# A change to a kernel

A Trainium2 kernel in raw Bass. Each change is traced through the code before it is run; then its result is given, and at the end why.

## The inputs

From the reference program:

~~~python
D_MODEL = 2048
BATCH = 1
SEQ = 256
DEPTH = 1
H_A = 8
DQK_A = 128
DV_A = 256
D_A = H_A * DV_A
QK_A = H_A * DQK_A
CHUNK = 64
CONV_K = 4
H_B = 16
D_NOPE = 128
D_ROPE = 64
D_HQK = D_NOPE + D_ROPE
D_VB = 128
D_B = H_B * D_VB
Q_LORA = 512
KV_LORA = 512
Q_BLOCK = 128
ROPE_THETA = 10000.0
EPS = 1e-6
NEG_INF = -1e30
SPLIT_SIZES = (QK_A, QK_A, D_A, D_A, H_A, H_A, D_A, Q_LORA, KV_LORA, D_ROPE, D_B, D_MODEL, D_MODEL)
N_IN = sum(SPLIT_SIZES)
MIX_WIDTH = D_MODEL
FOURIER_WIDTH = MIX_WIDTH // 2
N_FOURIER_GROUPS = 4
FOURIER_GROUP_DIM = FOURIER_WIDTH // N_FOURIER_GROUPS
ATTN_WIDTH = MIX_WIDTH - FOURIER_WIDTH
HEAD_DIM = 128
N_HEADS = ATTN_WIDTH // HEAD_DIM
WINDOW_DILATIONS = ((128, 1), (512, 4), (2048, 16))
D_FF = 4 * D_MODEL
IN_WIDTH = FOURIER_WIDTH + 3 * ATTN_WIDTH
RMS_EPS = 1e-6
_drawn_inputs = setup_inputs
def setup_inputs(seed=0):
    out = dict(first_inputs(seed))
    for name, value in second_inputs(seed + 1).items():
        if name != "x":
            out[name + "_2"] = value
    return out
def setup_inputs(seed=0):
    import zlib
    import numpy as np
    out = dict(_drawn_inputs(seed))
    spreads = {}
    factors = {'norm_g': 6.729,
     'mlstm_norm_g': 31.607,
     'q_lat_g': 8.0,
     'kv_lat_g': 8.0,
     'q_norm_g': 8.0,
     'k_norm_g': 8.0,
     'norm_mix_g_2': 19.491,
     'norm_mlp_g_2': 19.856,
     'norm_final_g_2': 7.493}
    for name, (base, spread) in spreads.items():
        noise = np.random.default_rng([zlib.crc32(name.encode()), seed]).standard_normal(out[name].shape)
        drawn = base * np.exp(spread * noise) if base else spread * noise
        out[name] = __import__('jax').numpy.asarray(drawn.astype(out[name].dtype))
    for name, factor in factors.items():
        out[name] = (out[name] * factor).astype(out[name].dtype)
    return out
~~~

## The kernel

This version passes the check below. Parts that the changes do not touch are left out, as marked.

~~~python
import concourse.bass as bass
from concourse import mybir
from contextlib import ExitStack, contextmanager
import numpy as np
P = 128
TOK, TT = 256, 2
D = 2048
KT = D // P
CW = 512
H_A, DK_A, DV_A = 8, 128, 256
H_B, D_NOPE, D_ROPE, D_HQK = 16, 128, 64, 192
H_2, HD_2 = 8, 128
LORA = 512
FG, FD = 4, 256
N_COS = FD // 2 + 1
N_SLABS = 4
EPS = 1e-6
BIG = 1e30
PIECE = 2 * CW
RING = 4
NORM_FULL = 8
NORM_LORA = 2
NORM_UP = 4
UP_W = 256
UP_CHUNKS = D // UP_W
UNITS = 1 + 4 * (4 + 4 + 8 + 4 + 2 + 8) + 14 + 4 * (4 + 4 + 4) + 4 * 8 + 4 * 4 + 4 * N_SLABS * 8
STEPS = 8
SUM_AT = (1, 2, 4, 5)
# ... lines 29 to 35 stand in the diff
UNITS_IN = 1 + 4 * 6
PAIRS_IN = 7
GROUPS_IN = (1, 4)
SUM_AT_IN = [(2, 5)] + [(3, 5)] * 4 + [(2, 5)] * 2
ORDER_IN = [(0, 2, 1, 3, 5, 4, 6, 7) if at[0] == 2 else (0, 2, 3, 1, 5, 4, 6, 7) for at in SUM_AT_IN]
def _sum_units():
    units = [UNITS_IN + STEPS * p + i for p in range(PAIRS_IN) for i in SUM_AT_IN[p]]
    units += [f + i for f in UNITS_MID for i in SUM_AT_MID]
    first = [UNITS_MLP + 32 * (q // 2) + 16 + STEPS * (q % 2) for q in range(PAIRS)]
    return units + [f + i for f in first for i in SUM_AT]
SUM_UNITS = _sum_units()
SUMS_IN = 2 * PAIRS_IN
SUMS_MID = PAIRS_MID * len(SUM_AT_MID)
PAIRS_PRE = PAIRS_IN + PAIRS_MID
MS_PRE = len(GROUPS_IN) + SUMS_MID
def _pieces():
    where, first = [], []
    for u in range(UNITS):
        first.append(len(where))
        if u in SUM_UNITS:
            where += [(u, 0, PIECE, False), (u, PIECE, CW, False), (u, 0, PIECE, True), (u, PIECE, PIECE, True)]
        else:
            where += [(u, 0, PIECE, False), (u, PIECE, PIECE, False)]
    return where, first
WHERE, FIRST_PIECE = _pieces()
PIECES = len(WHERE)
DEEP = FIRST_PIECE[UNITS_MLP]
RING_DEEP = RING + 2
def place_of(piece):
    if piece < DEEP:
        return piece % RING
    if piece >= PIECES - RING:
        return piece % RING + RING_DEEP
    n = (piece - DEEP) % RING_DEEP
    return RING + n if n < 2 else (DEEP + n - 2) % RING
CONSTS = {}
PARAMS = {}
def _columns(table, names):
    at = 0
    for name, n in names:
        table[name] = slice(at, at + n)
        at += n
    return at
N_CONSTS = _columns(CONSTS, [("ident", 128), ("attn_mask", 384), ("ml_mask", 256)])
EARLY = {}
N_EARLY = _columns(EARLY, [("tri", 128), ("ones", 128), ("inv_freq", 32)])
N_PARAMS = _columns(PARAMS, [("norm_g", 16), ("ml_g", 16), ("q_lat_g", 4), ("kv_lat_g", 4), ("q_nope_g", 1),
                             ("k_nope_g", 1), ("mix_g", 16), ("mlp_g", 16), ("conv_w", 64), ("gate_b", 16),
                             ("q_rope_g", 64), ("k_rope_g", 64)])
LATENT = ("r0", "v0", "r1", "v1", "k0", "v2", "k1", "v3", "k2", "q0", "k3", "q1", "q2", "q3")
def _latent_groups():
    put = {(c, j): [] for c in range(15) for j in range(8)}
    for c, name in enumerate(LATENT):
        kind, m = name[0], int(name[1])
        later = {"r": (4, 5), "k": (3, 4, 5), "q": (0, 1), "v": ()}[kind]
        for part, n in enumerate(later):
            put[c + 1 + n // 2, n % 2].append((kind, m, part))
    for g, at in enumerate(((8, 0), (9, 0), (13, 0), (13, 1), (14, 0), (14, 1), (14, 3), (14, 4))):
        put[at].append(("a", 0, g))
    return put
LATENT_GROUPS = _latent_groups()
ASIDE = (2, 3, 4)
class Tally:
    def __init__(self):
        self.n, self.reg, self.step = 0, None, 0
    def add(self, k=1):
        self.n += k
    def at(self, ahead=0):
        v = self.n + ahead
        return v if self.reg is None else self.reg * self.step + v
    def cycle(self, period):
        v = self.n // period + 1
        return v if self.reg is None else self.reg * (self.step // period) + v
@contextmanager
def loop(eng, count, steps):
    with eng.Fori(0, count) as i:
        first = {t: t.n for t in steps}
        for t, k in steps.items():
            t.reg, t.step = i, k
        yield i
    for t, k in steps.items():
        assert t.n == first[t] + k, (t.n - first[t], k)
        t.n, t.reg = first[t] + count * k, None
def build(nc, stream, x_in, consts_in, early_in, params_in, pos_in, dft_in, alibi_in, fg_in, wf_in, z_store, ga_store, gb_store,
          out):
    f32, f32r, i32 = mybir.dt.float32, mybir.dt.float32r, mybir.dt.int32
    ALU, ACT, AX = mybir.AluOpType, mybir.ActivationFunctionType, mybir.AxisListType
    MUL, ADD, SUB, MAX, MIN = ALU.mult, ALU.add, ALU.subtract, ALU.max, ALU.min
    ctx = ExitStack()
    with ctx:
        base = 16512
        K = 1024
        def place(name, shape, dt, kb):
            return nc.alloc_sbuf_tensor_at(name, shape, dt, offset=base + int(kb * K))
        raw = place("raw", [P, RING, 2 * PIECE], f32, 0)
        w_hi = place("w_hi", [P, RING, PIECE], f32r, 32)
        w_lo = place("w_lo", [P, RING, PIECE], f32r, 48)
        a_both = place("a_both", [P, KT, 2, TOK], f32r, 64)
        a_hi, a_lo = a_both[:, :, 0, :], a_both[:, :, 1, :]
        nat = place("nat", [P, TT, D], f32, 96)
        qk_t = place("qk_t", [P, 2 * H_A, TOK], f32, 112)
        v_a = place("v_a", [P, TT, H_A, DV_A + 1], f32, 128)
        lat_hi = place("lat_hi", [P, 8, TOK], f32r, 144.25)
        lat_lo = place("lat_lo", [P, 8, TOK], f32r, 152.25)
        z1 = place("z1", [P, TT, D], f32, 160.25)
        z2 = place("z2", [P, TT, D], f32, 176.25)
        scr = place("scr", [P, D], f32, 160.25)
        small = place("small", [P, TOK], f32, 170.25)
        qn_t = place("qn_t", [P, H_B, TOK], f32, 112)
        kn_t = place("kn_t", [P, H_B, TOK], f32, 128)
        yb = place("yb", [P, TT, D], f32, 144.25)
        qr_t = place("qr_t", [P, H_B // 2, TOK], f32, 160.25)
        kr_t = place("kr_t", [P, H_B // 2, TOK], f32, 168.25)
        v_b = place("v_b", [P, TT, D], f32, 176.25)
        xs_hi = place("xs_hi", [P, 2, 4, P], f32r, 144.25)
        xs_lo = place("xs_lo", [P, 2, 4, P], f32r, 148.25)
        joined = place("joined", [P, 4, CW], f32, 152.25)
        w_sum_vo = place("w_sum_vo", [P, 2, 2 * PIECE], f32, 160.25)
        w_sum_z = place("w_sum_z", [P, 2, 2 * PIECE], f32, 176.25)
        x_whole = place("x_whole", [P, CW], f32, 188.25)
        xs = place("xs", [P, 4, P], f32, 190.25)
        ga = place("ga", [P, TT, D], f32, 112)
        gb = place("gb", [P, TT, D], f32, 128)
        x_of = {"r0": place("x_r0", [P, TT, CW], f32, 64), "r1": place("x_r1", [P, TT, CW], f32, 72),
                "k0": place("x_k0", [P, TT, CW], f32, 80), "k2": place("x_k2", [P, TT, CW], f32, 76),
                "q0": place("x_q0", [P, TT, CW], f32, 72), "q1": place("x_q1", [P, TT, CW], f32, 76),
                "q2": place("x_q2", [P, TT, CW], f32, 92), "q3": place("x_q3", [P, TT, CW], f32, 88)}
        roped_of = [place("roped0", [P, TT, CW], f32, 68), place("roped1", [P, TT, CW], f32, 76)]
        shared_of = [place(f"shared{m}", [P, TT, 4 * D_ROPE], f32, kb) for m, kb in enumerate((84, 86, 84, 86))]
        rope_b = place("rope_b", [P, TT, CW], f32, 84)
        sq_odd = place("sq_odd", [P, TT, CW], f32, 88)
        sq_last = place("sq_last", [P, TT, CW], f32, 92)
        cos_g = place("cos_g", [P, TT, D_ROPE], f32, 94)
        sin_g = place("sin_g", [P, TT, D_ROPE], f32, 94.5)
        dft = place("dft", [P, 2, 3 * FD], f32, 112)
        wf = place("wf", [P, FG, 2, FD], f32, 118)
        g_sb = place("g_sb", [P, 2, 2, FD], f32, 126)
        cos_part = place("cos_part", [P, 2, N_COS], f32, 130)
        re_sb = place("re_sb", [P, 2, FD], f32, 134)
        y2 = place("y2", [P, TT, H_2 * HD_2], f32, 136)
        q2_t = place("q2_t", [P, H_2, TOK], f32, 144.25)
        k2_t = place("k2_t", [P, H_2, TOK], f32, 152.25)
        v2 = place("v2", [P, TT, H_2 * HD_2], f32, 160.25)
        uf = place("uf", [P, TT, FG * FD], f32, 168.25)
        alibi = place("alibi", [P, H_2, 2 * TOK], f32, 176.25)
        m_hi = place("m_hi", [P, KT, TOK], f32r, 112)
        m_lo = place("m_lo", [P, KT, TOK], f32r, 128)
        w_sum_mid = place("w_sum_mid", [P, 2, 2 * PIECE], f32, 160.25)
        mid_whole = place("mid_whole", [P, CW], f32, 168.25)
        mid_s = place("mid_s", [P, 4, P], f32, 170.25)
        mid_hi = [place(f"mid_hi{i}", [P, 4, P], f32r, 176.25 + 4 * i) for i in range(len(SUM_AT_MID))]
        mid_lo = [place(f"mid_lo{i}", [P, 4, P], f32r, 178.25 + 4 * i) for i in range(len(SUM_AT_MID))]
        w_hi_end = place("w_hi_end", [P, RING, PIECE], f32r, 64)
        w_lo_end = place("w_lo_end", [P, RING, PIECE], f32r, 80)
        w_hi_deep = place("w_hi_deep", [P, 2, PIECE], f32r, 144.25)
        w_lo_deep = place("w_lo_deep", [P, 2, PIECE], f32r, 152.25)
        ms_at = [160.25 + 4 * i for i in range(3)] + [190.25]
        ms_hi = [place(f"ms_hi{i}", [P, 4, P], f32r, ms_at[i]) for i in range(len(SUM_AT))]
        ms_lo = [place(f"ms_lo{i}", [P, 4, P], f32r, ms_at[i] + 2) for i in range(len(SUM_AT))]
        ms = place("ms", [P, 4, P], f32, 172.25)
        w_sum = place("w_sum", [P, 2, 2 * PIECE], f32, 174.25)
        fg = place("fg", [P, D], f32, 174.25)
        hi_places = [w_hi[:, i, :] for i in range(RING)] + [w_hi_deep[:, i, :] for i in range(2)]
        hi_places += [w_hi_end[:, i, :] for i in range(RING)]
        lo_places = [w_lo[:, i, :] for i in range(RING)] + [w_lo_deep[:, i, :] for i in range(2)]
        lo_places += [w_lo_end[:, i, :] for i in range(RING)]
        e_at = 180.25
        early = place("early", [P, N_EARLY], f32, e_at)
        mrow = place("mrow", [8, 2, P + TOK], f32, e_at + 2)
        sm = place("sm", [P, TT, 80], f32, e_at + 5)
        tmp = place("tmp", [P, TT, 32], f32, e_at + 6)
        f_nat = place("f_nat", [P, TT, 8], f32, e_at + 7)
        lf = place("lf", [P, TT, 8], f32, e_at + 7.25)
        at = 192.25
        cst = place("cst", [P, N_CONSTS], f32, at)
        at += N_CONSTS * 4 / K
        par = place("par", [P, N_PARAMS], f32, at)
        at += N_PARAMS * 4 / K
        at = -(-at * K // 32) * 32 / K
        stg = place("stg", [P, TT, CW], f32, at)
        stg2 = place("stg2", [P, TT, CW], f32, at + 4)
        at += 8
        drain = {2: stg2[:, 1, :], 3: stg[:, 0, :], 0: stg2[:, 0, :], 1: stg[:, 1, :]}
        joined_mid = {0: stg2[:, 0, :], 2: stg2[:, 1, :], 1: stg[:, 0, :], 3: stg[:, 1, :]}
        x_of["k1"] = x_of["k3"] = stg
        squares_of = {"r0": stg2, "r1": sq_odd, "k0": stg2, "k1": sq_odd, "k2": stg2, "q0": sq_odd, "k3": stg2,
                      "q1": sq_odd, "q2": stg2, "q3": sq_last}
        def little(name, shape, dt=f32):
            nonlocal at
            n = 1
            for s in shape[1:]:
                n *= s
            t = place(name, shape, dt, at)
            at += -(-n * 4 // 32) * 32 / K
            return t
        neg_half = little("neg_half", [P, 32])
        pick = little("pick", [P, 8], f32r)
        e_warm = pick[:, 0:1]
        kr = little("kr", [P, TT, 64])
        cos = little("cos", [P, TT, 32])
        sin = little("sin", [P, TT, 32])
        k_even = place("k_even", [P, TOK], f32, at)
        m_parts = little("m_parts", [P, TOK], f32r)
        a_nat = little("a_nat", [P, TT, 8])
        expm = little("expm", [P, TT, 8])
        pos_i = little("pos_i", [P, TT], i32)
        pos_f = little("pos_f", [P, TT])
        ss1 = little("ss1", [P, TT])
        ms1 = little("ms1", [P, TT])
        inv1 = little("inv1", [P, TT])
        ss_l = little("ss_l", [P, 2, TT])
        ms_l = little("ms_l", [P, 2, TT])
        inv_l = little("inv_l", [P, 2, TT])
        ml_ss = little("ml_ss", [P, TT])
        ml_r = little("ml_r", [P, TT])
        ml_t = little("ml_t", [P, TT])
        ml_ms = little("ml_ms", [P, TT])
        ml_f = little("ml_f", [P, TT])
        ss_kr = little("ss_kr", [P, TT])
        ss_q = little("ss_q", [P, TT, H_B])
        ss_qr = little("ss_qr", [P, TT, H_B])
        inv_q = little("inv_q", [P, TT, H_B])
        ss_k = little("ss_k", [P, TT, 4])
        inv_k = little("inv_k", [P, TT, 4])
        nmax = little("nmax", [P, 2, TT])
        nb = little("nb", [P, 2, TT])
        den = little("den", [P, 2, TT])
        rden = little("rden", [P, TT])
        ss2 = little("ss2", [P, TT, 4])
        inv2 = little("inv2", [P, TT])
        inv3 = little("inv3", [P, TT])
        inv3_sq = little("inv3_sq", [P, TT])
        inv3_neg = little("inv3_neg", [P, TT])
        inv4 = little("inv4", [P, TT])
        k_rot = (k_even[:, :], cst[:, CONSTS["ml_mask"]])
        assert base + at * K <= nc.sbuf_usable_end, (at, nc.sbuf_usable_end)
        def psum(name, shape=(P, 512)):
            return ctx.enter_context(nc.psum_tensor(name, list(shape), f32))
        proj_all = psum("proj", (P, 4, 512))
        proj = [proj_all[:, i, :] for i in range(4)]
        tbank = [psum(f"tbank{i}") for i in range(2)]
        bank_a = psum("bank_a")
        bank_b = psum("bank_b")
        parts = (tbank + [bank_a, bank_b], proj)
        parts_in = ([bank_a, bank_b] + tbank, proj)
        x_banks = tbank + [proj[2], proj[3], bank_a, bank_b] + tbank
        ident = cst[:, CONSTS["ident"]]
        def w_sums(i):
            if i < 2 * 5:
                return w_sum_vo[:, i % 2, :]
            if i < SUMS_IN:
                return w_sum_z[:, i % 2, :]
            if i < SUMS_IN + SUMS_MID:
                return w_sum_mid[:, (i - SUMS_IN) % len(SUM_AT_MID) % 2, :]
            return w_sum[:, i % 2, :]
        def par_c(name, i=0):
            s = PARAMS[name]
            return par[:, s.start + i:s.start + i + 1]
        def sem(name):
            return ctx.enter_context(nc.semaphore(name))
        first_half = sem("first_half")
        raw_landed = [sem(f"raw_landed{i}") for i in range(RING)]
        w_rounded = sem("w_rounded")
        w_rest = sem("w_rest")
        w_used = sem("w_used")
        proj_read = sem("proj_read")
        t_done = sem("t_done")
# ... lines 303 to 495 left out
        def _(pe):
# ... lines 497 to 622 left out
            def stg_slot(j, n, by=by_dve, at=(1, 2)):
                if j == 1:
                    pe.wait_ge(staged, n)
                if j in at:
                    group(from_nat(stg, at.index(j)), by)
# ... lines 628 to 767 left out
            def probs_b(h):
                pe.wait_ge(p_ready, h + 1)
                group(lambda b: stg[:, h % 2, b * P:(b + 1) * P], by_act, n=3)
# ... lines 771 to 810 left out
            def pair_mid(m):
# ... lines 812 to 814 left out
                for step in range(STEPS):
                    if step == SUM_AT_MID[0]:
                        pe.wait_ge(proj_read, chunk.at() * 2)
                    if step in SUM_AT_MID:
                        i = SUM_AT_MID.index(step)
                        sum_step(2 * step, whole, mixed, a_hi, a_lo, mid_hi[i], mid_lo[i],
                                 len(GROUPS_IN) + len(SUM_AT_MID) * m + i + 1, i == 0, i == len(SUM_AT_MID) - 1)
# ... lines 822 to 849 left out
            def probs_2(h):
                pe.wait_ge(p_ready, H_B + h + 1)
                group(lambda b: stg[:, h % 2, b * P:(b + 1) * P], by_act)
# ... lines 853 to 1025 left out
        def _(act):
# ... lines 1027 to 1029 left out
            def chain(ins):
                ins.then_inc(act_seq, 1)
                seq.add()
                act.wait_ge(act_seq, seq.at())
# ... lines 1034 to 1114 left out
            def stage(inv, n):
                for t, b in enumerate(banks()):
                    last = A(stg[:, t, :], b[:, :], ACT.Copy, scale=inv[:, t:t + 1])
# ... lines 1118 to 1143 left out
            def take_o(p, n):
                act.wait_ge(whole_added, 4 * (p + 1))
                for t in range(TT):
                    if n == 0:
                        act.wait_ge(gated, tiles.at(2))
                        A(stg[:, t, :], joined[:, 2 * t, :], ACT.Sigmoid, scale=inv1[:, t:t + 1]).then_inc(proj_read, 1)
# ... lines 1150 to 1153 left out
            def take_z(p, n):
                act.wait_ge(whole_added, 4 * (p + 1))
                for t in range(TT):
                    act.wait_ge(gated, tiles.at(2))
                    A((stg, stg2)[n][:, t, :], joined[:, 2 * t + n, :], ACT.Sigmoid, scale=inv1[:, t:t + 1]).then_inc(sig, 1)
# ... lines 1159 to 1187 left out
            for i in range(2):
# ... lines 1189 to 1197 left out
                for t in range(TT):
                    square_sum(stg2[:, t, :], stg[:, t, :], ss_l[:, i, t:t + 1])
            for h in range(H_A):
                def slot(j, h=h):
# ... lines 1202 to 1206 left out
                    if j == 4:
                        act.wait_ge(ml_o, h + 1)
                        for t, b in enumerate((bank_b, bank_a)):
                            A(stg[:, t, 0:DV_A], b[:, 0:DV_A], ACT.Square, accum_out=ml_ss[:, t:t + 1]).then_inc(ml_q, 1)
# ... lines 1211 to 1259 left out
            def heads_b(n):
# ... lines 1261 to 1266 left out
                if odd and h + 1 < H_B:
                    h += 1
                    act.wait_ge(b_ready, h + 1)
                    s = stg[:, h % 2, :]
# ... lines 1271 to 1319 left out
            def round_mid(m, j):
                i = j - 3
                if 0 <= i < len(SUM_AT_MID):
                    act.wait_ge(ms_summed, len(GROUPS_IN) + len(SUM_AT_MID) * m + i + 1)
                    A(mid_hi[i][:, :, :], mid_s[:, :, :], ACT.Copy).then_inc(ms_rounded, 1)
            def pair_mid(m, inner):
                for step in range(STEPS):
                    def slot(j):
                        inner(step, j)
                        if step == SUM_AT_MID[-1] + 1 and j == 0:
# ... lines 1330 to 1334 left out
                    pieces(4 if step in SUM_AT_MID else 2, slot=slot)
# ... lines 1336 to 1348 left out
            def pair_gates(step, j):
                plain = [s for s in range(STEPS) if s not in SUM_AT_MID]
# ... lines 1351 to 1398 left out
            def heads_2(n):
# ... lines 1400 to 1404 left out
                if odd and h + 1 < H_2:
                    h += 1
                    act.wait_ge(b_ready, H_B + h + 1)
                    s = stg[:, h % 2, :]
# ... lines 1409 to 1482 left out
            def pair(q):
                for step in range(STEPS):
                    def slot(j):
                        if q % 2 == 0 and step == 0 and j == 0:
                            round_hidden(UP_CHUNKS - 1)
                        if step == SUM_AT[-1] and j == 2:
# ... lines 1489 to 1496 left out
                            A(stg[:, 0, :], m, ACT.Copy).then_inc(m_copied, 1)
# ... lines 1498 to 1503 left out
            for n in range(N_SLABS):
                for c in range(UP_CHUNKS):
# ... lines 1506 to 1521 left out
                    A(stg[:, c % 2, :].rearrange("p (f t) -> p f t", f=2), b, ACT.Copy).then_inc(crossed, 1)
# ... lines 1523 to 1546 left out
        def _(dve):
            piece, done, chunk, tr, seq, his = (Tally() for _ in range(6))
            V = nc.vector
            def chain(ins):
                ins.then_inc(dve_seq, 1)
                seq.add()
                dve.wait_ge(dve_seq, seq.at())
# ... lines 1554 to 1750 left out
            def take_o(n):
# ... lines 1752 to 1754 left out
                for t in range(TT):
                    tiles.add()
                    dve.wait_ge(sig, tiles.at())
                    chain(V.tensor_tensor(stg2[:, t, :], stg2[:, t, :], stg[:, t, :], MUL))
# ... lines 1759 to 1762 left out
            def take_z(n):
                i = (tiles.n - 8) // 2
                for t in range(TT):
                    tiles.add()
                    dve.wait_ge(sig, tiles.at())
                    V.scalar_tensor_tensor(z1[:, t, i * CW:(i + 1) * CW], joined[:, 2 * t + n, :], inv1[:, t:t + 1],
                                           (stg, stg2)[n][:, t, :], MUL, MUL).then_inc(gated, 1)
# ... lines 1770 to 1937 left out
                    last.then_inc(k_scaled, 1)
            def latent_slot(c, j):
                latent_behind(c, j)
                for kind, m, part in LATENT_GROUPS[c, j]:
                    if kind == "a":
                        low(a_hi, a_lo, 2 * part, "ml_g", 2 * part, [bank_b] if part in ASIDE else tbank)
                        aside.add(part in ASIDE)
                    else:
                        tr.add()
            def finish_head(h, n, dst, gate):
                dve.wait_ge(o_done, n + 1)
                chain(V.reciprocal(rden[:, :], den[:, h % 2, :]))
                for t in range(TT):
                    o, b = dst[:, t, h * P:(h + 1) * P], bank_b[:, t * P:(t + 1) * P]
                    if gate:
                        last = V.scalar_tensor_tensor(o, b, rden[:, t:t + 1], o, MUL, MUL)
                    else:
                        last = V.tensor_scalar(o, b, rden[:, t:t + 1], None, MUL)
                last.then_inc(o_read, 1)
            def turn_tail(j, g=None):
                if 1 <= j <= 6:
                    low(a_hi, a_lo, 2 * (j - 1), g, 2 * (j - 1))
            def turn_head(j, g=None):
                if 2 <= j <= 3:
                    low(a_hi, a_lo, 2 * (j + 4), g, 2 * (j + 4))
            def heads_b(n):
                h, odd = divmod(n, 2)
                if not odd:
                    if h >= 0:
                        tr.add()
                    h += 1
                    if h == H_B:
                        return
                    s = stg[:, h % 2, 0:384]
                    dve.wait_ge(s_done, h + 1)
                    if h > 1:
                        dve.wait_ge(o_done, h - 1)
                    V.tensor_tensor(s, bank_a[:, 0:384], cst[:, CONSTS["attn_mask"]], ADD).then_inc(s_read, 1)
                    dve.wait_ge(s_read, h + 1)
                    V.tensor_reduce(nmax[:, h % 2, 0:1], s[:, 0:P], AX.X, MAX, negate=True).then_inc(dve_seq, 1)
                    seq.add()
                    chain(V.tensor_reduce(nmax[:, h % 2, 1:2], s[:, P:384], AX.X, MAX, negate=True))
                    if h % 4 == 0:
                        dve.wait_ge(pow_done, (14, 16, 17, 18)[h // 4])
                    V.tensor_tensor(nb[:, h % 2, :], nmax[:, h % 2, :], inv_q[:, :, h], MUL).then_inc(b_ready, 1)
                elif h >= 0:
                    if h % 4 == 0:
                        dve.wait_ge(yb_in[h // 4], 16)
                    finish_head(h, h, yb, True)
            for c in range(len(LATENT)):
                def slot(j, c=c):
                    latent_slot(c, j)
                    if c == 13:
                        heads_b(j - 2)
                pieces(NORM_LORA, slot=slot)
                if LATENT[c][0] == "v":
                    m = int(LATENT[c][1])
                    if m == 0:
                        dve.wait_ge(z_out, 16 * 6)
                    dve.wait_ge(proj_read, chunk.n * 2)
                    V.tensor_scalar(v_b[:, 0, m * CW:(m + 1) * CW], banks()[0][:, :], inv_l[:, 1, 0:1], None,
                                    MUL).then_inc(proj_read, 1)
                else:
                    chunk.add()
            for c in range(4):
                def slot(j, c=c):
                    if c == 0:
                        latent_slot(14, j)
                    heads_b(8 * c + j)
                    if c == 3:
                        turn_tail(j)
                pieces(slot=slot)
                chunk.add()
            def sums_mid(m, j):
                i, n = j - 3, len(SUM_AT_MID)
                at = len(GROUPS_IN) + n * m
                if 1 <= i <= n:
                    dve.wait_ge(ms_rounded, at + i)
                    V.tensor_tensor(mid_lo[i - 1][:, :, :], mid_s[:, :, :], mid_hi[i - 1][:, :, :].bitcast(f32),
                                    SUB).then_inc(ms_rest, 1)
                if 0 <= i < n:
                    g = SUM_AT_MID[i]
                    dve.wait_ge(ms_rest, at + i)
                    chain(V.tensor_tensor(mid_whole[:, :].rearrange("p (a b) -> p a b", a=2),
                                          a_hi[:, 2 * g:2 * g + 2, :].bitcast(f32),
                                          a_lo[:, 2 * g:2 * g + 2, :].bitcast(f32), ADD))
                    x = mid_whole[:, :].rearrange("p (b c) -> p b c", b=4)
                    V.tensor_tensor(mid_s[:, 0, :], x[:, 0, :], x[:, 1, :], ADD)
                    chain(V.tensor_tensor(mid_s[:, 1, :], x[:, 1, :], x[:, 3, :], SUB))
                    chain(V.tensor_tensor(mid_s[:, 2, :], x[:, 3, :], mid_s[:, 0, :], SUB))
                    V.tensor_tensor(mid_s[:, 3, :], x[:, 2, :], mid_s[:, 2, :], ADD).then_inc(ms_summed, 1)
            def join_mid(m, part):
                mixed, s = proj, joined_mid
                if part == 0:
                    dve.wait_ge(m_copied, PAIRS_IN + m + 1)
                    chain(V.tensor_tensor(s[2], mixed[2][:, :], s[0], ADD))
                    V.tensor_tensor(s[1], mixed[1][:, :], s[2], ADD).then_inc(dve_seq, 1)
                    seq.add()
                else:
                    chain(V.tensor_tensor(s[2], mixed[3][:, :], s[2], ADD))
                    V.tensor_tensor(s[3], mixed[1][:, :], s[2], ADD).then_inc(part_read, 1)
                    dve.wait_ge(part_read, 5 * (PAIRS_IN + m) + 1)
                    dve.sem_inc(proj_read, 4)
            def whole_ready(m, i):
                if i < 3:
                    dve.wait_ge(part_done, 3 * (PAIRS_IN + m) + i + 1)
                else:
                    dve.wait_ge(w_used, done.at(RING + 2))
            def pair_mid(m, inner, end):
                for step in range(STEPS):
                    def slot(j):
                        inner(step, j)
                        if step == SUM_AT_MID[-1] + 1:
                            join_mid(m, j)
                            if j == 1:
                                inner(STEPS, 0)
                    if step == STEPS - 1:
                        end()
                    pieces(4 if step in SUM_AT_MID else 2, slot=slot)
                chunk.add(2)
            def gate_a(c):
                for t in range(TT):
                    y = nat[:, t, c * CW:(c + 1) * CW]
                    dve.wait_ge(sig, 8 + 8 + 4 * c + 2 * t + 2)
                    V.tensor_tensor(y, y, ga[:, t, c * CW:(c + 1) * CW], MUL).then_inc(dve_seq, 1)
                    seq.add()
            def gate_b(c):
                for t, b in enumerate(banks()):
                    cols = slice(c * CW, (c + 1) * CW)
                    y = nat[:, t, cols]
                    V.tensor_tensor(stg2[:, t, :], b[:, :], gb[:, t, cols], MUL).then_inc(proj_read, 1)
                    dve.wait_ge(proj_read, chunk.at(-1) * 2 + t + 1)
                    dve.wait_ge(dve_seq, seq.at())
                    V.tensor_tensor(y, y, stg2[:, t, :], ADD).then_inc(gated, 1)
            def end_gates():
                whole = parts_in[0]
                dve.wait_ge(dve_seq, seq.at())
                for i, o in enumerate(MID_ORDER):
                    t, n = divmod(o, 2)
                    cols = slice((1 + n) * CW, (2 + n) * CW)
                    s, y = joined_mid[o], nat[:, t, cols]
                    whole_ready(0, i)
                    V.tensor_tensor(s, whole[o][:, :], s, SUB if o in (1, 2) else ADD).then_inc(part_read, 1)
                    dve.wait_ge(part_read, 5 * PAIRS_IN + 2 + i)
                    chain(V.tensor_tensor(s, s, gb[:, t, cols], MUL))
                    V.tensor_tensor(y, y, s, ADD).then_inc(gated, 1)
            def first_gates(j):
                turn_head(j)
                sums_mid(0, j)
            def pair_gates(step, j):
                plain = [s for s in range(STEPS) if s not in SUM_AT_MID]
                if step == plain[1] and j == 1:
                    gate_a(1)
                if step == STEPS:
                    gate_a(2)
            def last_gates(j):
                turn_tail(j)
                if j == 7:
                    gate_a(3)
            pieces(slot=first_gates)
            gate_a(0)
            gate_b(0)
            pair_mid(0, pair_gates, end_gates)
            pieces(slot=last_gates)
            gate_b(3)
            def add_chunk(c, other):
                for t, b in enumerate(banks()):
                    o = nat[:, t, c * CW:(c + 1) * CW]
                    V.tensor_tensor(o, b[:, :], other[:, t, c * CW:(c + 1) * CW], ADD).then_inc(res_ready, 1)
                    res.add()
# ... lines 2108 to 2152 left out
            def heads_2(n):
                h, odd = divmod(n, 2)
                if not odd:
# ... lines 2156 to 2161 left out
                    s = stg[:, h % 2, :]
# ... lines 2163 to 2229 left out
            def add_mixed(q, part):
                mixed, n1 = parts[1 - q % 2], 2 * (q % 2)
                out = lambda t, n: nat[:, t, (n1 + n) * CW:(n1 + n + 1) * CW]
                u, w = stg[:, 0, :], stg[:, 1, :]
# ... lines 2234 to 2278 left out
            for n in range(N_SLABS):
                for c in range(UP_CHUNKS):
# ... lines 2281 to 2300 left out
                    V.tensor_tensor(s.rearrange("p (f t) -> p f t", f=2), b,
                                    stg[:, c % 2, :].rearrange("p (f t) -> p f t", f=2), ADD).then_inc(proj_read, 2)
# ... lines 2303 to 2345 left out
def _around_pair(w):
    return [_units(w[:, :CW]), _pair_units(w[:, CW:3 * CW], SUM_AT_MID), _units(w[:, 3 * CW:])]
# ... lines 2348 to 2443 left out
~~~

## The check

Each version is built for the chip and then run in the instruction-level simulator with its race detector on. The run must end, and the outputs must be finite and agree with the reference within bounds. A version can fail by a data race, a semaphore race, a deadlock, NaN or inf, wrong values, a read of memory that it has not written, or a refusal by the build. The simulator fills memory that was never written with NaN and refuses most reads of bytes that still belong to an earlier tile.

## Change 1, to the kernel above

~~~diff
--- before.py
+++ after.py
@@ -29,7 +29,7 @@
 PAIRS = 2 * N_SLABS - 1
 END_ORDER = (2, 3, 0, 1)
 UNITS_MLP = UNITS - N_SLABS * 32
-SUM_AT_MID = (1, 3, 5)
+SUM_AT_MID = (1, 2, 4, 5)
 UNITS_MID = (155, 171, 219)
 PAIRS_MID = len(UNITS_MID)
 MID_ORDER = (2, 0, 3, 1)
~~~

### Trace

1. The diff has one hunk. `SUM_AT_MID` goes from three steps (1, 3, 5) to four (1, 2, 4, 5). It touches `SUM_UNITS`, `SUMS_MID`, `MS_PRE`, `WHERE`, `PIECES`, `DEEP`, the lists `mid_hi`/`mid_lo`, `w_sums`, the `plain` lists, the counts on `ms_summed`, `ms_rounded` and `ms_rest`, and the packing in `_around_pair`.

2. Space. `mid_hi[3]` lies at 176.25 + 12 = 188.25 and `mid_lo[3]` at 190.25, each 4·128·4 = 2 KiB. The end is 192.25, exactly where `cst` begins, so there is no overlap with constants.

3. Who held 188.25..192.25? `v_b[:, 1, 1024:]`, heads 8 to 15. The DVE runs `finish_head` for head 15 (waiting `o_done` for 16) before `first_gates`. ACT's `round_mid` waits `ms_summed`, which the DVE raises later. The new write to `mid_hi[3]` is therefore behind the last read of `v_b`. `alibi` (176.25..192.25) already overlapped the first three pairs of buffers, but the wait of its load is among lines left out.

4. Piece numbers. Before the MLP there are 231 units and 14 + 9 sum units: 462 + 46 = 508 pieces. Now it is 14 + 12: 514. `DEEP` % 4 goes from 0 to 2. Piece 513 takes place 1, 514 and 515 take places 4 and 5, and 516 takes (514 + 0) % 4 = 2, so the ring continues. The MLP has 256 + 56 = 312 pieces, 52 rounds of six; the last four take `piece % 4 + 6`, four different places. This closes.

5. Do the input sums fit the slots? `sums_mid` has i = j − 3. With n = 4, the sums run at j = 3, 4, 5, 6 and the last subtraction into `mid_lo[3]` at j = 7. A chunk of four units has eight slots, so j = 7 exists. Counts for m = 0: `at` = 2, `ms_summed` 3..6, `ms_rest` 3..6; PE asks for 2 + 4·0 + i + 1 = 3..6. They agree. Tiles read are 2g, 2g+1 with g up to 5, thus tile 11, as before; `turn_tail` made 0..11 in the preceding chunk.

6. `plain` was [0, 2, 4, 6, 7] and is [0, 3, 6, 7]. The DVE's `gate_a(1)` moves to step 3, with `gate_a(2)` still at step 6, j = 1. If ACT's sigmoids are spread over `plain`, some come as late as step 7. ACT at step 7 reuses places of step 5's last pieces, which the DVE has already passed, so a cycle does not follow from what is printed. ACT's body is left out.

7. Weight sums. `w_sums` gives slots 0, 1, 0, 1 instead of 0, 1, 0. `w_sum_mid` is 2·2048·4 = 16 KiB at 160.25: slot 0 is 160.25..168.25, slot 1 is 168.25..176.25. `mid_whole` (168.25) and `mid_s` (170.25) lie inside slot 1. When is slot 1 first written against the last read of `mid_s`?

8. Before: slot 1 belonged to step 3, unit 155 + 3 = 158. The last read of `mid_s` was at j = 6, in unit 154. With four raw slots, unit 158 takes the slot of unit 154, the unit of j = 6 and 7. Whether the order comes from the ring is not shown by this.

9. After: slot 1 belongs to step 2, unit 157, whose raw slot is that of unit 153, pieces j = 4 and 5. `mid_whole` and `mid_s` are now written at j = 6 and read at j = 6 and 7 (`round_mid`, and `V.tensor_tensor(mid_lo[i - 1]..., mid_s..., mid_hi...)`). Ring release of unit 153 does not cover those accesses. The slot is needed one unit earlier while its overlay is busy one piece longer.

10. Does another wait cover it? The producer of `w_sums` is in lines left out, so an explicit wait on `ms_rest` cannot be excluded. The engines are independent and ordered only through semaphores, as the Trainium skill's architecture overview says; if neither such a wait nor anything else orders them, the sum write and the `mid_s` accesses are unordered.

11. Later overlays: for m = 1, `mid_whole` is written in units 167..170, after the DVE consumed slot 1 of unit 160. In the MLP, `w_sum` starts at i = 26, slot 0, long after unit 227. Both are calm.

12. Weighing: layout, counts and ring close. The one margin lost is slot 1 of `w_sum_mid` over `mid_s`. If unguarded, it is met as a data race in the first mid pair; an explicit wait would let it pass.

Verdict before the run: it fails with a data race (chance of passing: 41 in 100).

### Result

The version read memory that it had not written, or went out of bounds.

~~~text
RuntimeError: Attempt to read data for sbuf tensor mid_s_111 (id: 68) accessed memory that's potentially conflicting with
  - w_sum_mid_109 (line 129, 
~~~

## Trying a fix

Step 9 found it: slot 1 of `w_sum_mid` (168.25..176.25) holds `mid_s` at 170.25, and is now wanted from unit 157 while j = 6 and 7 still use it. The message names that pair; its second entry is cut. `mid_whole` at 168.25 shares the slip. Both need bytes outside the weight sums.

~~~diff
--- before.py
+++ after.py
@@ -182,6 +182,4 @@
         m_lo = place("m_lo", [P, KT, TOK], f32r, 128)
         w_sum_mid = place("w_sum_mid", [P, 2, 2 * PIECE], f32, 160.25)
-        mid_whole = place("mid_whole", [P, CW], f32, 168.25)
-        mid_s = place("mid_s", [P, 4, P], f32, 170.25)
         mid_hi = [place(f"mid_hi{i}", [P, 4, P], f32r, 176.25 + 4 * i) for i in range(len(SUM_AT_MID))]
         mid_lo = [place(f"mid_lo{i}", [P, 4, P], f32r, 178.25 + 4 * i) for i in range(len(SUM_AT_MID))]
@@ -215,4 +213,6 @@
         stg = place("stg", [P, TT, CW], f32, at)
         stg2 = place("stg2", [P, TT, CW], f32, at + 4)
+        mid_whole = stg[:, 0, :]
+        mid_s = stg[:, 1, :].rearrange("p (a b) -> p a b", a=4)
         at += 8
         drain = {2: stg2[:, 1, :], 3: stg[:, 0, :], 0: stg2[:, 0, :], 1: stg[:, 1, :]}
~~~

The halves of `stg` hold 2 KiB each, exactly the two scratch tiles. Head 15 is past `o_done` before the first sum, and `joined_mid` writes `stg` no earlier than step 6, after the DVE has waited for `ms_rounded`. No space is added. The risks are an unseen `stg` use in the chunk before the third mid pair, and a second fault around the fourth sum or the moved `gate_a(1)`. Passing seems likelier than not. Chance of passing: 72 in 100.

The patched version passed the check.

The run confirms that nothing else in the change fails the check once `mid_whole` and `mid_s` lie in `stg`; the patched version was not run on a chip. The patch cures the fault: the weight sums share no bytes with the scratch, all four sum steps stay, and no wait is added. It gives up the independence of the scratch from `stg`, which probabilities and `joined_mid` also use. That no left-out line uses `stg` in conflict with the scratch rests on the passing run.

## Why change 1 failed

The deciding rule is that scratch placed over a rotating slot must have its last access ordered before the slot's next fill. It comes from the overlapping `place` offsets and from `w_sums`, which picks the slot by `(i - SUMS_IN) % len(SUM_AT_MID) % 2`. Before the change, slot 1 was first filled for unit 158, after the last reads of `mid_s`, in unit 154. The producer's waits are left out; the refused read shows that slot 1 was filled before that read of `mid_s`. A chip reading after that write would use weight sums as activations.

The trace in hindsight. Steps 7 to 9 reached the fault. Step 12 went wrong in naming it: "If unguarded, it is met as a data race". It assumed the race detector would speak first. The two tensors are separate but placed over the same bytes, and the check refuses a read of bytes that now hold another tensor's data. Here the overwrite came before the read, and that refusal was the first report.

Step 11 called the later overlays calm after testing only one direction. For m = 1, `mid_s` is used in units 168 to 170 and slot 1 is written for unit 173, whose raw slot is that of unit 169. For m = 2, unit 221 follows unit 217 in the same way. Both repeat the lost margin, as `UNITS_MID` shows; the patched version moves the scratch for all three pairs at once.

Steps 2, 4 and 5 recount correctly.

To carry over. When a list that selects work steps changes, recompute which unit first fills each rotating slot and compare it with the last access of any scratch placed over that slot, for every pair. If the overlay is another named tensor and the overwrite can come before the read, this check may report a refused read rather than a data race.
